# A change to a kernel

A Trainium2 kernel in raw Bass. Each change is traced through the code before it is run; then its result is given, and at the end why.

## The inputs

From the reference program:

~~~python
D_MODEL = 1024
BATCH = 1
SEQ = 256
DEPTH = 2
HEAD_DIM = 64
D_MIX = D_MODEL
POOL_WIDTH = D_MIX // 4
POOL_WINDOWS = (2, 4, 8, 16)
POOL_GROUP = POOL_WIDTH // len(POOL_WINDOWS)
MOBA_WIDTH = D_MIX // 4
MOBA_HEADS = MOBA_WIDTH // HEAD_DIM
MOBA_BLOCK = 256
MOBA_TOPK = 3
MOBA_QCHUNK = 32
DIL_WIDTH = D_MIX // 4
DIL_HEADS = DIL_WIDTH // HEAD_DIM
DILATIONS = ((128, 1), (512, 4), (2048, 16))
CONV_WIDTH = D_MIX - POOL_WIDTH - MOBA_WIDTH - DIL_WIDTH
CONV_KERNEL = 31
ROPE_THETA = 500000.0
ROPE_DIMS = HEAD_DIM // 4
D_FF = 2816
RMS_EPS = 1e-6
LN_EPS = 1e-5
NEG_INF = -1e30
OFF_POOL = 0
OFF_MOBA = OFF_POOL + POOL_WIDTH
OFF_DIL = OFF_MOBA + 3 * MOBA_WIDTH
OFF_CONV = OFF_DIL + 3 * DIL_WIDTH
D_IN = OFF_CONV + 2 * CONV_WIDTH
GRID_W = 64
CTX_LEN = 256
EPS = 1e-6
NEG_INF_2 = -1e30
MIX_WIDTH = D_MODEL
A_GROUPS = 4
A_CHUNK = 128
A_WIDTH = MIX_WIDTH // 2
A_GDIM = A_WIDTH // A_GROUPS
B_HEADS = 8
B_WIDTH = MIX_WIDTH - A_WIDTH
B_HDIM = B_WIDTH // B_HEADS
def setup_inputs(seed=0):
    out = dict(first_inputs(seed))
    for name, value in second_inputs(seed + 1).items():
        if name != "x":
            out[name + "_2"] = value
    return out
def setup_inputs(seed=0):
    import zlib
    import numpy as np
    out = dict(_drawn_inputs(seed))
    spreads = {}
    factors = {'conv_b': 6.396,
     'conv_ln_b': 8.0,
     'a_b_s_2': 3.235,
     'a_v_g_2': 5.624,
     'b_rpb_2': 6.343,
     'c_q_g_2': 8.0,
     'c_k_g_2': 8.0,
     'conv_b_2': 5.417}
    for name, (base, spread) in spreads.items():
        noise = np.random.default_rng([zlib.crc32(name.encode()), seed]).standard_normal(out[name].shape)
        drawn = base * np.exp(spread * noise) if base else spread * noise
        out[name] = __import__('jax').numpy.asarray(drawn.astype(out[name].dtype))
    for name, factor in factors.items():
        out[name] = (out[name] * factor).astype(out[name].dtype)
    return out
~~~

## The kernel

This version passes the check below. Parts that the changes do not touch are left out, as marked.

~~~python
from contextlib import ExitStack
import numpy as np
import concourse.bass as bass
from concourse import mybir
F = mybir.dt.float32
R = mybir.dt.float32r
I32 = mybir.dt.int32
ACT = mybir.ActivationFunctionType
ALU = mybir.AluOpType
AX = mybir.AxisListType.X
MUL, ADD, SUB = ALU.mult, ALU.add, ALU.subtract
DEPTH = 2
NF = 22
SLOTS = 3
NEG = -1e30
C_ALL = {"ident": 128, "mean1024": 128, "mean256": 128, "headcols": 2, "rope1": 128, "rope2": 128, "invf": 1, "pick": 2}
C_ONE = {"causal": 512, "dilated": 512, "invcnt": 512, "pool_w": 512}
C_TWO = {"cos2": 256, "sin2": 256, "near": 256, "a_b_s": 512, "a_v_g": 512, "a_w_s": 512}
VECS = {"eps6": 1, "eps5": 1, "ffn1_norm": 16, "mix_norm": 16, "ffn2_norm": 16, "final_norm": 8, "pool_scale": 4,
        "conv_w": 124, "conv_b": 4, "conv_ln_g": 4, "conv_ln_b": 4, "norm_g": 128, "b_ada": 192, "c": 16,
        "q_g": 1, "k_g": 1, "conv_w_2": 264, "conv_b_2": 88}
def columns(names):
    at, out = 0, {}
    for n, k in names.items():
        out[n] = (at, k)
        at += k
    return out, at
class Signal:
    def __init__(self, sem, step):
        self.sem, self.step, self.count, self.at, self.known = sem, step, 0, {}, False
    def tick(self, key):
        self.count += self.step
        self.also(key)
        return self.sem, self.step
    def also(self, key):
        if not self.known:
            self.at[key] = self.count
    def __getitem__(self, key):
        return self.sem, self.at[key] if self.known else self.at.get(key, 0)
class Counting:
    def any(self, *args, **kw):
        return self
    wait_ge = then_inc = matmul = transpose = activation = tensor_copy = tensor_tensor = any
    tensor_scalar = scalar_tensor_tensor = tensor_reduce = reciprocal = memset = any
# ... lines 45 to 52 stand in the diff
    for l in range(DEPTH):
        for f in ("ffn1", "ffn2"):
            for j in range(11):
                out += [(f"{f}_gate", 11 * l + j), (f"{f}_up", 11 * l + j)]
            out += [(f"{f}_down", 11 * l + j) for j in range(11)]
            if f == "ffn1":
                out += [("w_in", 9 * l + j) for j in (7, 8, 0, 4, 5, 6, 1, 2, 3)]
                out += [("w_out", 4 * l + j) for j in range(4)]
    for l in range(DEPTH):
        if l == 0:
            out += [("w_in_ab", j) for j in (2, 3, 0, 1, 4, 5, 6, 7, 8, 9)]
            out += [("w_out_ab", j) for j in range(4)]
        else:
            out += [("w_qkv", j) for j in (0, 1, 4, 2, 3, 5)]
            out += [("w_out_c", j) for j in range(4)]
        for j in range(11):
            out += [("w_up", 22 * l + j), ("w_up", 22 * l + 11 + j)]
        out += [("w_down", 11 * l + j) for j in range(11)]
    return out
def program(nc, a, out):
    with ExitStack() as ctx:
        def sb(name, shape, dt=F):
            return ctx.enter_context(nc.sbuf_tensor("s_" + name, shape, dt))
        raw = sb("raw", [128, SLOTS, 2048])
        wh = sb("wh", [128, SLOTS, 2048], R)
        wl = sb("wl", [128, SLOTS, 2048], R)
        X = sb("X", [128, 2, 8, 256])
        xx = sb("xx", [128, 2, 8, 512], R)
        xh, xl = xx[:, 0, :, :], xx[:, 1, :, :]
        big = sb("big", [128, 11264])
        hh = sb("hh", [128, 2, 512], R)
        hl = sb("hl", [128, 2, 512], R)
        tmp = sb("tmp", [128, 6, 512])
        aux = sb("aux", [128, 2, 512])
        ropes = sb("ropes", [128, 2, 256])
        ca_at, ca_n = columns(C_ALL)
        c1_at, c1_n = columns(C_ONE)
        c2_at, c2_n = columns(C_TWO)
        v_at, v_n = columns(VECS)
        ca = sb("ca", [128, ca_n])
        cb = sb("cb", [128, max(c1_n, c2_n)])
        vec = sb("vec", [128, v_n])
        st = sb("st", [128, 8, 16])
        mod = sb("mod", [128, 2, 48, 2])
        pick = sb("pick", [128, 26])
        ones = pick[:, 24:26]
        tiny = sb("tiny", [128, 1])
        rcol = sb("rcol", [128, 8])
        hcol = sb("hcol", [128, 48])
        bcol = sb("bcol", [128, 2, 24])
        ps = [ctx.enter_context(nc.psum_tensor(f"ps{i}", [128, 512], F)) for i in range(8)]
        signals = []
        def signal(name, step=1):
            signals.append(Signal(ctx.enter_context(nc.semaphore("s_" + name)), step))
            return signals[-1]
        vec_in, ca_in, pos_in = (signal(n, 16) for n in ("vec_in", "ca_in", "pos_in"))
        norm_in, x_in = signal("norm_in", 16), [signal(f"x_in{i}", 16) for i in range(2)]
        first_raw = [signal(f"first_raw{i}", 16) for i in range(2)]
        cb_in, ctx_in, out_done = (signal(n, 16) for n in ("cb_in", "ctx_in", "out_done"))
        raw_in = [signal(f"raw_in{i}", 16) for i in range(SLOTS)]
        ada_in = [signal(f"ada_in{i}", 16) for i in range(2)]
        bias_in = [signal(f"bias_in{i}", 16) for i in range(4)]
        product = signal("product")
        w_high, x_high, squared, rooted = (signal(n) for n in ("w_high", "x_high", "squared", "rooted"))
        gated, copied, exped, turned = (signal(n) for n in ("gated", "copied", "exped", "turned"))
        half, shifted, gain_row, table = (signal(n) for n in ("half", "shifted", "gain_row", "table"))
# ... lines 119 to 126 left out
        rows_in, rows_summed, columns_out = signal("rows_in", 16), signal("rows_summed"), signal("columns_out")
        multiplied, folded = signal("multiplied"), signal("folded")
# ... lines 129 to 153 left out
        unit = {nj: u for u, nj in enumerate(order)}
        four = unit["ffn2_down", 11]
        place, taken_from, given_to, last, now = [], [], {}, {}, -1
        for u, (name, j) in enumerate(order):
# ... lines 158 to 196 left out
        before = {("mix", 0): ("ffn1", 0), ("ffn2", 0): ("mix", 0), ("ffn1", 1): ("ffn2", 0), ("mix", 1): ("ffn1", 1),
                  ("ffn2", 1): ("mix", 1), ("final", 0, 0): ("ffn2", 1)}
# ... lines 199 to 204 left out
        qk = {n: big[:, 1084 + 512 * i:1596 + 512 * i] for i, n in enumerate(("qd", "kd", "qm", "km"))}
        vs = {n: big[:, 3132 + 512 * i:3644 + 512 * i].rearrange("p (a f) -> p a f", f=256)
              for i, n in enumerate(("vd", "vm"))}
# ... lines 208 to 211 left out
        cpad = big[:, 10816:11248].rearrange("p (k n) -> p k n", k=8)
        rows = X[:, 1, :, :]
        def row_sum(f):
            i = (f - 32) % 4 if f < 36 else (f - 36) % 3
            return big[:, 9728 + 256 * i:9984 + 256 * i]
# ... lines 217 to 296 left out
        class Attention:
# ... lines 298 to 308 left out
            def last_of(self, p):
                return max(u for u, (n, _) in enumerate(self.units) if n == p)
# ... lines 311 to 398 left out
        def tensor(pe):
# ... lines 400 to 413 left out
            def chunks(u, banks, keys, N, x_waits=None, k_major=False, lo=0, aside={}, at=None, last=True):
# ... lines 415 to 419 left out
                steps = [(k, c) for k in range(8) for c in range(2)] if k_major else \
                    [(k, c) for c in range(2) for k in range(8)]
                for n, (k, c) in enumerate(steps):
# ... lines 423 to 435 left out
            def halves(u, banks, key, x_waits=None, aside={}):
# ... lines 437 to 439 left out
                steps = [(k, c) for k in range(8) for c in range(2)] if x_waits or u == 1 else \
                    [(k, c) for c in range(2) for k in range(8)]
                for n, (k, c) in enumerate(steps):
# ... lines 443 to 455 left out
            def tokens(u, banks, keys, tiles, x_waits=None, together=False, aside={}, last=True, source=None):
                pe.wait_ge(*w_low[u])
                if together:
                    claim(banks[0])
                    steps = [(k, i) for k in range(8) for i in range(2)]
                else:
                    steps = [(k, i) for i in range(len(tiles)) for k in range(8)]
                for n, (k, i) in enumerate(steps):
# ... lines 464 to 488 left out
            def fill():
# ... lines 490 to 492 left out
                if f == 0:
                    pe.wait_ge(*gated["c"])
# ... lines 495 to 498 left out
                for k in range(8):
                    rows = slice(32 * (k % 4), 32 * (k % 4) + 32)
                    m = mm(ps[7][rows, 256:512], cpad[:, k, 22 - 2 * i:54 - 2 * i], w[:, k, :], i == 0 and k < 4,
                           i == 11 and k >= 4)
                m.then_inc(*product.tick(("fill", f)))
            def row_sums(fs):
                pe.wait_ge(*rows_summed[fs[-1]])
                pe.wait_ge(*cleared["ones"])
                claim(6)
                for i, f in enumerate(fs):
                    for c in range(2):
                        m = mm(ps[6][:, 4 * i + 2 * c:4 * i + 2 * c + 2], row_sum(f)[:, 128 * c:128 * c + 128], ones,
                               i + c == 0, True)
                m.then_inc(*product.tick(("row sums", fs[-1])))
                freed[6] = columns_out[fs[-1]]
# ... lines 514 to 528 left out
            def conv_down(s, l, streams, aside={}):
                steps = [(j, q) for j in range(9) for q in streams] + [(j, q) for q in streams for j in (9, 10)]
                for n, (j, q) in enumerate(steps):
# ... lines 532 to 536 left out
                    for i, (f, b) in enumerate(todo):
# ... lines 538 to 554 left out
            def gains(key, banks):
                for h, b in enumerate(banks):
# ... lines 557 to 603 left out
            def turns_beside(s):
                if s == ("ffn1", 0):
# ... lines 606 to 609 left out
            def down_tokens(s, name, l, then, aside):
# ... lines 611 to 619 left out
                for n in range(10):
                    pe.wait_ge(*w_low[unit[name, 11 * l + n]])
                    pe.wait_ge(*x_low[s, "h", n])
                    for f in range(2):
                        if f and n in aside:
                            aside[n]()
                        if f and 11 + n in SUMS_AT[s]:
                            row_sums(SUMS_AT[s][11 + n])
# ... lines 628 to 643 left out
            def ffn(tag, l, then, aside={}):
                s = (tag, l)
                x_waits = [[x_low[s, "x", k]] for k in range(8)]
                for j in range(11):
                    if s == ("ffn2", 1) and j == 10:
                        ada_columns(2)
                    for i, part in enumerate(("gate", "up")):
                        first = j + i == 0
                        beside = turns_beside(s) if first else {(12 if s == ("ffn1", 0) else 4): lambda: roots(s, 6)} if j == 0 else {}
                        banks = ffn_banks[(2 * j + i) % 3]
                        halves(unit[f"{tag}_{part}", 11 * l + j], banks, (s, part, j), x_waits if first else None, beside)
                        for c, b in enumerate(banks):
# ... lines 656 to 658 left out
                    if j in SUMS_AT[s]:
                        row_sums(SUMS_AT[s][j])
# ... lines 661 to 698 left out
            def unit_scores(A, u):
                for j, (q, off, n) in enumerate(A.parts(u)):
# ... lines 701 to 742 left out
            def mixer(l):
# ... lines 744 to 779 left out
                def back():
# ... lines 781 to 788 left out
                    freed[b] = gated[s, "ln", 1]
# ... lines 790 to 812 left out
                for j in range(4):
                    b = at["out", j]
                    tokens(unit["w_out", 4 * l + j], [b], [(s, "out", j)], (0, 1), None if j else [[w] for w in mix_in],
                           not j, {8: lambda j=j: turn(("ffn2", l), j - 1)} if j else {8: back, 12: fill}, source=mix_at)
                    freed[b] = resid[s, j]
            def out_proj(l, name, streams, x_waits, aside):
                order_ = [(0, q) for q in streams] + [(j, q) for q in streams for j in (1, 2, 3)]
                for n, (j, q) in enumerate(order_):
# ... lines 821 to 824 left out
            def even():
# ... lines 826 to 831 left out
                freed[0] = gated["even", "va", 2, 1]
                tokens(u[3], [1], [("even", "va", 3, 1)], (2, 3), None, True, last=False)
                freed[1] = gated["even", "va", 3, 1]
# ... lines 835 to 838 left out
                freed[4] = gated["even", "va", 2, 0]
                tokens(u[3], [5], [("even", "va", 3, 0)], (0, 1), None, True)
                freed[5] = gated["even", "va", 3, 0]
                chunks(u[0], [2, 3], [("even", "u", 0, 0), ("even", "u", 0, 1)], 256, None, True, 0, at=(0, False))
                def project(j, banks, after):
                    chunks(u[j], banks, [("even", "u", j, 0), ("even", "u", j, 1)], 512)
                    for c, b in enumerate(banks):
# ... lines 846 to 854 left out
                freed[2], freed[3] = gated["even", "u", 0, 0], gated["even", "u", 0, 1]
                project(1, [6, 7], [gated["even", "u", 1, c] for c in range(2)])
# ... lines 857 to 879 left out
            def conv_ffn(l, streams, first_aside, aside, down_aside):
# ... lines 881 to 887 left out
                for n, q in enumerate(streams):
# ... lines 889 to 896 left out
                for i in range(2):
                    for c, b in enumerate(first_banks[i]):
                        freed[b] = tapped[s, i, 0, c]
                for j in range(1, 11):
                    for i in range(2):
                        bs = banks()
                        chunks(unit["w_up", 22 * l + 11 * i + j], bs, [(s, "up", i, j, c) for c in range(len(bs))], N)
                        for c, b in enumerate(bs):
# ... lines 905 to 987 left out
            for l in range(DEPTH):
                ffn("ffn1", l, ("mix", l))
                mixer(l)
                if l == 0:
                    ffn("ffn2", l, ("ffn1", 1))
                else:
                    ffn("ffn2", l, None, {2: lambda: stat(C, 3, 5, summed[C]), 3: lambda: spread(C, 4, 6, normed[C, 3]),
# ... lines 995 to 1020 left out
        def scalar(act):
# ... lines 1022 to 1079 left out
            def enter_first(s):
# ... lines 1081 to 1099 left out
                act.wait_ge(*cleared["cpad"])
                act.activation(cpad[:, :, 22:24], v("c", 0, 16).rearrange("p (k s) -> p k s", s=2), ACT.Silu).then_inc(
                    *gated.tick("c"))
# ... lines 1103 to 1108 left out
            def ffn(tag, l, aside={}, beside_down={}):
# ... lines 1110 to 1112 left out
                for j in range(11):
# ... lines 1114 to 1120 left out
                    act.activation(T(j % 2), T(j % 2), ACT.Silu).then_inc(*gated.tick((s, j)))
# ... lines 1122 to 1125 left out
                for n in range(11):
# ... lines 1127 to 1130 left out
                    if n and (n < 10 or s == ("ffn2", 1)):
# ... lines 1132 to 1164 left out
            def unit_exps(A, u):
                for i, hd in A.pair_of(u):
# ... lines 1167 to 1169 left out
                    for j, (q, off, n) in enumerate(A.parts(u)):
# ... lines 1171 to 1194 left out
            def mixer(l):
# ... lines 1196 to 1212 left out
                act.activation(T(4), T(4), ACT.Sigmoid).then_inc(*gated.tick((s, "g")))
# ... lines 1214 to 1257 left out
                for c in range(2):
                    act.wait_ge(*product[s, "back"])
                    act.activation(T(2)[:, 256 * c:256 * c + 256], ps[at["back"]][:, 256 * c:256 * c + 256], ACT.Silu,
                                   bias=v("conv_ln_b", 2 * l + c), scale=v("conv_ln_g", 2 * l + c)).then_inc(
                                       *gated.tick((s, "ln", c)))
                for c in range(2):
                    act.wait_ge(*gated[s, "ln", c])
# ... lines 1265 to 1268 left out
                s2 = ("ffn2", l)
# ... lines 1270 to 1293 left out
            def ctx_squares():
                C = ("pre", 0, 1)
                act.wait_ge(*modulated[0])
                act.wait_ge(*hidden[("ffn2", 1), 10])
# ... lines 1298 to 1312 left out
            def gains(key, banks):
                for h, b in enumerate(banks):
# ... lines 1315 to 1354 left out
            def even():
# ... lines 1356 to 1367 left out
                for j in (2, 3):
                    for n in range(2):
                        act.wait_ge(*product["even", "va", j, n])
                        act.activation(VA[:, 2 * n:2 * n + 2, 256 * (j - 2):256 * (j - 2) + 256],
                                       pair(ps[{0: 4, 1: 0}[n] + j - 2][:, :]), ACT.Gelu_apprx_tanh).then_inc(
                                           *gated.tick(("even", "va", j, n)))
                for j, banks in ((0, (2, 3)), (1, (6, 7))):
                    for c in range(2):
                        act.wait_ge(*product["even", "u", j, c])
                        act.activation(Ue[:, 2 * j + c, :], ps[banks[c]][:, :], ACT.Gelu_apprx_tanh).then_inc(
                            *gated.tick(("even", "u", j, c)))
# ... lines 1379 to 1432 left out
            def conv_ffn(l, streams, aside, chain):
# ... lines 1434 to 1439 left out
                def middle(i, j, bs):
                    for c, b in enumerate(bs):
# ... lines 1442 to 1451 left out
                def silu(j):
                    for c in range(ns):
                        t = conv_tile(ns, 1, j, c)
                        act.wait_ge(*tapped[s, 1, j, c])
                        act.activation(T(t), T(t), ACT.Silu).then_inc(*gated.tick((s, j, c)))
# ... lines 1457 to 1478 left out
                for n, (j, q) in enumerate(order_):
# ... lines 1480 to 1483 left out
                    if not chain(n, ahead):
# ... lines 1485 to 1567 left out
            enter_first(("ffn1", 0))
            ffn("ffn1", 0, {4: lambda: sines(1), 7: lambda: sines(0)})
            enter(("mix", 0))
            mixer(0)
            ffn("ffn2", 0)
            enter(("ffn1", 1))
            ffn("ffn1", 1)
            enter(("mix", 1))
            mixer(1)
            ffn("ffn2", 1, {}, {1: ctx_squares, 2: ctx_root} | {
# ... lines 1578 to 1605 left out
        def vector(dve):
# ... lines 1607 to 1613 left out
            def add_squares(key, b, acc, t):
# ... lines 1615 to 1617 left out
                dve.tensor_tensor(acc, acc, t, ADD).then_inc(*summed.tick((key, b)))
# ... lines 1619 to 1624 left out
                                      MUL).then_inc(*scaled.tick((key, "diag")))
            def x_low_parts(s, p):
                for c in range(2):
                    dve.wait_ge(*x_high[s, p])
                    dve.scalar_tensor_tensor(out=xl[:, 2 * p + c, 0:256], in0=ps[p][:, 256 * c:256 * c + 256],
                                             scalar=gain(s, 2 * p + c), in1=f32(xh[:, 2 * p + c, 0:256]), op0=MUL,
                                             op1=SUB).then_inc(*x_low.tick((s, "x", 2 * p + c)))
            def residual(s, b):
                dve.wait_ge(*product[s, "down", b])
                dve.scalar_tensor_tensor(out=piece(b), in0=ps[b][:, :], scalar=Rh[:, b % 2:b % 2 + 1], in1=piece(b),
                                         op0=MUL, op1=ADD).then_inc(*resid.tick((s, b)))
            def sums(s):
                dve.wait_ge(*squared[s, 3])
                dve.tensor_tensor(ss, sq[:, 0:2], sq[:, 2:4], ADD).then_inc(*summed.tick(s))
            def roots(s):
                dve.wait_ge(*rooted[s])
                dve.reciprocal(Rc, sd).then_inc(*scaled.tick((s, "r")))
                dve.wait_ge(*scaled[s, "r"])
                dve.tensor_scalar(Rh, Rc, 0.5, None, MUL).then_inc(*scaled.tick((s, "half")))
                for t in range(2):
                    dve.tensor_scalar(T(4)[:, 128 * t:128 * t + 128], const("ident"), Rc[:, t:t + 1], 256.0, MUL,
                                      MUL).then_inc(*scaled.tick((s, "diag")))
            def enter(s):
                tag, l = prev = before[s]
                residual(prev, 0)
                residual(prev, 1)
                residual(prev, 2)
                x_low_parts(s, 0)
                x_low_parts(s, 1)
                residual(prev, 3)
                sums(s)
                x_low_parts(s, 2)
                x_low_parts(s, 3)
                roots(s)
                low_after(unit[f"{tag}_down", 11 * l + 9])
                low_after(unit[f"{tag}_down", 11 * l + 10])
            def low_half(u, i):
                at = slice(1024 * i, 1024 * i + 1024)
                dve.wait_ge(*w_high[u if i else ("first half", u)])
                dve.tensor_tensor(wl[:, u, at], raw[:, u, at], f32(wh[:, u, at]), SUB).then_inc(
                    *w_low.tick(u if i else ("first half", u)))
            def enter_first(s):
                for i in range(2):
                    for k in range(4 * i, 4 * i + 4):
                        dve.wait_ge(*x_high[s, k])
                        dve.scalar_tensor_tensor(out=xl[:, k, 0:256], in0=X[:, 1, k, :], scalar=gain(s, k),
                                                 in1=f32(xh[:, k, 0:256]), op0=MUL, op1=SUB).then_inc(
                                                     *x_low.tick((s, "x", k)))
                    low_half(0, i)
                for i in range(2):
                    low_half(1, i)
                sums(s)
                dve.wait_ge(*ca_in[0])
                dve.wait_ge(*vec_in[0])
                roots(s)
                low_part(2)
                low_part(3)
            def hid_low(s, n, hid, j, q):
                dve.wait_ge(*x_high[s, "h", n])
                dve.tensor_tensor(pair(hl[:, n % 2, :]), hid[:, 2 * j:2 * j + 2, 256 * q:256 * q + 256],
                                  f32(pair(hh[:, n % 2, :])), SUB).then_inc(*x_low.tick((s, "h", n)))
            def add_up(s, part, j, i, t):
                for c, b in enumerate(ffn_banks[(2 * j + i) % 3]):
                    dve.wait_ge(*product[s, part, j, c])
                    dve.tensor_reduce(t[:, 256 * c:256 * c + 256], ps[b][:, :].rearrange("p (s t) -> p t s", s=2), AX,
                                      ADD).then_inc(*added.tick((s, part, j, c)))
# ... lines 1691 to 1696 stand in the diff
                    if j == 10:
                        hid_low(s, 0, hid, 0, 0)
                        hid_low(s, 1, hid, 1, 0)
                    u = unit[f"{tag}_gate", 11 * l + j]
                    if j >= 2:
                        dve.wait_ge(*hidden[s, j - 2])
                    add_up(s, "gate", j, 0, T(j % 2))
                    dve.wait_ge(*copied[s, "roots"])
# ... lines 1705 to 1716 stand in the diff
                    if n >= 1 and n + 1 < 11:
                        hid_low(s, n + 1, hid, n + 1, 0)
                    if n >= 8 and n in beside_down:
                        beside_down[n]()
                    if n and (n < 10 or s == ("ffn2", 1)):
# ... lines 1722 to 1729 stand in the diff
                dve.tensor_copy(mod[:, 1, a:a + n, :], ps[6][:, 0:2 * n].rearrange("p (c s) -> p c s", s=2)).then_inc(
                    *columns_out.tick(fs[-1]))
            ang, kk, rr = aux[:, 0, 0:256], aux[:, 1, 0:256], aux[:, 0, 256:512]
            def angles_done(i, key=0):
                i.then_inc(*angle.tick(key))
                dve.wait_ge(angle.sem, angle.count)
            def angles():
                dve.wait_ge(*pos_in[0])
                angles_done(dve.tensor_copy(kk, ropes[:, 0, :].bitcast(I32)))
                angles_done(dve.tensor_scalar(ang, kk, const("invf"), None, MUL))
            def whole_turns(shift):
                MAGIC = 12582912.0
                angles_done(dve.tensor_scalar(kk, ang, float(1 / (2 * np.pi)), shift, MUL, ADD))
                angles_done(dve.tensor_scalar(kk, kk, MAGIC, None, ADD))
                angles_done(dve.tensor_scalar(kk, kk, -MAGIC, None, ADD))
            def remainders(which):
                C1, C2 = 6.28125, 1015 / 2.0 ** 19
                C3 = float(np.float32(2 * np.pi - C1 - C2))
                if not which:
                    dve.wait_ge(*copied["sin", 1])
                angles_done(dve.scalar_tensor_tensor(out=rr, in0=kk, scalar=-C1, in1=ang, op0=MUL, op1=ADD))
                angles_done(dve.scalar_tensor_tensor(out=rr, in0=kk, scalar=-C2, in1=rr, op0=MUL, op1=ADD))
                angles_done(dve.scalar_tensor_tensor(out=rr, in0=kk, scalar=-C3, in1=rr, op0=MUL, op1=ADD))
                if not which:
                    angles_done(dve.tensor_scalar(rr, rr, float(np.pi / 2), None, ADD))
                angles_done(dve.tensor_scalar(rr, rr, 3.1415925, -3.1415925, ALU.min, ALU.max), ("sin", which))
            def rope_pair(x, m, t, b, dst, cos, sin, t2, final):
                dve.wait_ge(*product[m])
                dve.tensor_tensor(pair(t2), pair(ps[b][:, :]), both(sin), MUL).then_inc(*roped.tick((*x, "sin")))
                dve.tensor_tensor(pair(dst), pair(t), both(cos), MUL).then_inc(*roped.tick((*x, "cos")))
                dve.wait_ge(*roped[(*x, "cos")])
                dve.tensor_tensor(dst, dst, t2, ADD).then_inc(*roped.tick(final))
            def masks(H, p):
                for h, hd in H.pair_of(p):
                    for q in range(2):
                        if hd["mask"]:
                            e, S = H.e(h, q, hd["W"][q]), H.score(h, q)
                            for lo, hi, mk in hd["mask"](q):
                                dve.wait_ge(*product[H.name, "s", h, q if H.banks2(h) else 1])
                                for w in hd["mask_in"]:
                                    dve.wait_ge(*w)
                                if h >= len(H.E):
                                    dve.wait_ge(*product[H.name, "t", h - len(H.E), 1])
                                if mk is None:
                                    i = dve.tensor_scalar(e[:, lo:hi], S[:, lo:hi], 0.125, None, MUL)
                                else:
                                    i = dve.scalar_tensor_tensor(out=e[:, lo:hi], in0=S[:, lo:hi], scalar=0.125, in1=mk,
                                                                 op0=MUL, op1=ADD)
                                i.then_inc(*masked.tick((H.name, h, q)))
                    for q in range(2):
                        c = cols(2 * h + q)
                        if hd["mask"]:
                            dve.wait_ge(*masked[H.name, h, q])
                            src = H.e(h, q, hd["W"][q])
                        else:
                            dve.wait_ge(*product[H.name, "s", h, q if H.banks2(h) else 1])
                            src = H.score(h, q)
                        dve.tensor_reduce(c[:, 0:1], src, AX, ALU.max, negate=True).then_inc(
                            *row_max.tick((H.name, h, q)))
                    if not hd["mask"]:
                        for q in range(2):
                            c = cols(2 * h + q)
                            dve.wait_ge(row_max.sem, row_max.count)
                            dve.tensor_scalar(c[:, 0:1], c[:, 0:1], 0.125, None, MUL).then_inc(
                                *row_max.tick((H.name, h, q)))
            def over_sums(H, p):
# ... lines 1796 to 1803 left out
            def unit_maxima(A, u):
                for i, hd in A.pair_of(u):
                    S, parts = ps[A.bank(u, i)], A.parts(u)
                    dve.wait_ge(*product[A.name, "s", u, i])
                    if hd["mask"]:
                        for w in hd["mask_in"]:
                            dve.wait_ge(*w)
                        dve.tensor_tensor(S[:, 0:256], S[:, 0:256], hd["mask"](parts[0][0]), ADD).then_inc(
# ... lines 1812 to 1818 left out
            def unit_divide(A, u):
# ... lines 1820 to 1824 left out
                for i, hd in A.pair_of(u):
                    for j, (q, off, w) in enumerate(A.parts(u)):
# ... lines 1827 to 1836 left out
            def mixer(l):
# ... lines 1838 to 1856 left out
                dve.wait_ge(*gated[s, "g"])
# ... lines 1858 to 1861 left out
                def conv(n):
                    for k, c in taps[:n]:
                        wk = v("conv_w", 62 * l + 2 * k + c)
                        src = hc[:, c, k:k + 256]
                        if k == 0:
                            dve.wait_ge(*mixed[s, "h"])
                            dve.wait_ge(*cleared["hc", l])
                            i = dve.tensor_scalar(yc[:, c, :], src, wk, v("conv_b", 2 * l + c), MUL, ADD)
                        else:
                            dve.wait_ge(*tapped[s, k - 1, c])
                            i = dve.scalar_tensor_tensor(out=yc[:, c, :], in0=src, scalar=wk, in1=yc[:, c, :], op0=MUL,
                                                         op1=ADD)
# ... lines 1874 to 1878 left out
                def windows():
# ... lines 1880 to 1883 left out
                    dve.tensor_tensor(W1[:, :, 1:272], U[:, :, 1:272], U[:, :, 0:271], ADD).then_inc(*mixed.tick((s, "w2")))
                    conv(1)
                    dve.wait_ge(*mixed[s, "w2"])
                    dve.tensor_tensor(W2[:, 1, 3:272], W1[:, 1, 3:272], W1[:, 1, 1:270], ADD).then_inc(
                        *mixed.tick((s, "w4", 1)))
                    dve.tensor_tensor(W2[z, 0, 3:272], W1[z, 0, 3:272], W1[z, 0, 1:270], ADD).then_inc(
# ... lines 1890 to 1892 left out
                    dve.tensor_tensor(W1[:, 1, 7:272], W2[:, 1, 7:272], W2[:, 1, 3:268], ADD).then_inc(*mixed.tick((s, "w8")))
                    conv(1)
                    dve.wait_ge(*mixed[s, "w8"])
                    dve.tensor_tensor(W2[z, 1, 15:272], W1[z, 1, 15:272], W1[z, 1, 7:264], ADD).then_inc(
# ... lines 1897 to 1969 left out
                s2 = ("ffn2", l)
                for j in range(4):
                    dve.wait_ge(*product[s, "out", j])
                    dve.tensor_tensor(Xt[:, :, 256 * j:256 * j + 256], pair(ps[at["out", j]][:, :]),
                                      Xt[:, :, 256 * j:256 * j + 256], ADD).then_inc(*resid.tick((s, j)))
# ... lines 1975 to 1977 left out
                sums(s2)
# ... lines 1979 to 1981 left out
            def modulation(l):
# ... lines 1983 to 1985 left out
                dve.tensor_tensor(flat[:, 0:n], ps[7][:, 96 * l:96 * l + n], v("b_ada", 96 * l, n), ADD).then_inc(
                    *modulated.tick((l, "sum")))
                if l:
                    dve.wait_ge(*columns_out[47])
                    dve.tensor_tensor(flat[:, n:96], flat[:, n:96], v("b_ada", 96 + n, 96 - n), ADD).then_inc(
                        *modulated.tick((l, "sum")))
                g = v("norm_g", 64 * l, 64).rearrange("p (f k s) -> p f k s", k=8, s=2)
                for n, (c, f) in enumerate(((1, 0), (2, 1), (4, 2), (5, 3))):
                    src = mod[:, l, 8 * c:8 * c + 8, :]
                    dve.wait_ge(*modulated[l, "sum"])
                    if n % 2 == 0:
                        i = dve.scalar_tensor_tensor(out=src, in0=src, scalar=1.0, in1=g[:, f], op0=ADD, op1=MUL)
# ... lines 1998 to 2015 left out
            def chain_sums(key, acc, tiles):
                for b in range(1, 4):
                    add_squares(key, b, T(acc), T(tiles[b]))
# ... lines 2019 to 2032 left out
            def bound_evict(B, b, bank):
# ... lines 2034 to 2036 left out
                if B[0] == "m":
                    rows = gain_rows[B][b // 2][:, 256 * (b % 2):256 * (b % 2) + 256]
                    i = dve.tensor_tensor(Ys[q][:, :, 256 * b:256 * b + 256], pair(ps[bank][:, :]), both(rows), MUL)
# ... lines 2040 to 2042 left out
            def bound_sum(B, n):
# ... lines 2044 to 2048 left out
                dve.tensor_reduce(bound(q, ("sum", n)), m, AX, ADD).then_inc(*summed.tick((B, n)))
# ... lines 2050 to 2054 left out
            def bound_resid(B):
                q = B[2]
                bound_over(B, 0)
                for b in range(4):
                    dve.wait_ge(*y_out[B, 3])
                    dve.scalar_tensor_tensor(out=half_of(Xs[q], b), in0=half_of(Ys[q], b),
                                             scalar=bound(q, ("over", 0))[:, b % 2:b % 2 + 1], in1=half_of(Xs[q], b),
                                             op0=MUL, op1=ADD).then_inc(*resid.tick((*B, b)))
# ... lines 2063 to 2070 left out
            def bound_low(B, mods, *ps_):
                q = B[2]
                for p in ps_:
# ... lines 2074 to 2076 left out
                    for c in range(2):
                        A, S = mods(2 * p + c, q)
                        dve.wait_ge(*x_high[norm_of(B), p])
                        dve.tensor_scalar(t[:, 256 * c:256 * c + 256], ps[turn_bank[B][p]][:, 256 * c:256 * c + 256],
                                          A, S, MUL, ADD).then_inc(*shifted_low.tick((norm_of(B), p)))
# ... lines 2082 to 2089 left out
            def even():
                H = even_heads()
                for b in range(4):
                    residual(("ffn2", 1), b)
                sums(F0)
# ... lines 2095 to 2109 left out
                for t in range(4):
                    src, c = VA[:, t, :], cols(t)
                    for j in (2, 3):
                        dve.wait_ge(*gated["even", "va", j, t // 2])
# ... lines 2114 to 2124 left out
                for g, b in ((0, 4), (1, 5), (2, 0), (3, 3)):
# ... lines 2126 to 2129 left out
                    dve.tensor_tensor(t.rearrange("p (n i) -> p n i", i=128),
                                      ps[b][:, :].rearrange("p (n i) -> p n i", i=128),
                                      bs[:, g, :].unsqueeze(1).to_broadcast([128, 4, 128]), ADD).then_inc(
                                          *mixed.tick(("even", "gate", g)))
                    dve.wait_ge(*mixed["even", "gate", g])
                    dve.wait_ge(*gated["even", "u", g // 2, g % 2])
# ... lines 2136 to 2171 left out
            def conv_ffn(l, streams, aside, chain):
# ... lines 2173 to 2178 left out
                def sides(i, j, bs):
                    for c, b in enumerate(bs):
                        P3, T3 = pair(ps[b][:, :]), pair(T(conv_tile(ns, i, j, c)))
                        subs = [(c, slice(0, 2))] if ns == 2 else [(n, slice(n, n + 1)) for n in range(2)]
                        for k, sl in subs:
                            f = 132 * l + 22 * i + 2 * j + k
                            dve.wait_ge(*shifted[s, i, j, c, subs[-1][0]])
                            dve.scalar_tensor_tensor(out=T3[:, sl, 1:256], in0=P3[:, sl, 0:255], scalar=v("conv_w_2", f),
                                                     in1=T3[:, sl, 1:256], op0=MUL, op1=ADD).then_inc(
                                                         *tapped.tick((s, i, j, c, "left", k)))
                        for k, sl in subs:
                            f = 132 * l + 88 + 22 * i + 2 * j + k
                            dve.wait_ge(*tapped[s, i, j, c, "left", k])
                            dve.scalar_tensor_tensor(out=T3[:, sl, 0:255], in0=P3[:, sl, 1:256], scalar=v("conv_w_2", f),
                                                     in1=T3[:, sl, 0:255], op0=MUL, op1=ADD).then_inc(
                                                         *tapped.tick((s, i, j, c)))
                def multiply(j):
                    for c in range(ns):
                        dst = (hid[:, 2 * j + c:2 * j + c + 1, :] if ns == 2 else hid[:, 2 * j:2 * j + 2, :])
                        dve.wait_ge(*gated[s, j, c])
# ... lines 2199 to 2223 left out
                for n, (j, q) in enumerate(order_):
# ... lines 2225 to 2227 left out
                    if not chain(n, ahead):
# ... lines 2229 to 2231 left out
            def odd():
# ... lines 2233 to 2264 left out
                def turn_k(n):
# ... lines 2266 to 2270 left out
                    dve.tensor_tensor(Ko[:, n, 0:256], Ko[:, n, 0:256], T(5)[:, at], ADD).then_inc(
# ... lines 2272 to 2303 left out
                low_after(u[5])
                B = ("m", 1, 0)
                for j in range(3):
                    bound_evict(B, j, j)
                    low_after(unit["w_out_c", j])
                bound_sum(B, 0)
                bound_evict(B, 3, 3)
                bound_resid(B)
                bound_norm(B)
                bound_low(B, pre_ffn(1), 0, 1, 2, 3)
                low_after(unit["w_out_c", 3])
            enter_first(("ffn1", 0))
            dve.tensor_reduce(pick[:, 0:24], const("ident").rearrange("p (g j) -> p j g", g=4)[:, 0:24, :], AX, ADD).then_inc(
                *picked.tick(0))
            ffn("ffn1", 0, {2: lambda: (angles(), whole_turns(0.0)), 3: lambda: remainders(1), 5: lambda: whole_turns(0.25), 6: lambda: remainders(0)})
            enter(("mix", 0))
            mixer(0)
            ffn("ffn2", 0)
            enter(("ffn1", 1))
            ffn("ffn1", 1)
            enter(("mix", 1))
            mixer(1)
            def final_gains():
                dve.wait_ge(*x_low[C, 3])
                gain_diagonals("final", 0, 1)
            ffn("ffn2", 1, {10: lambda: modulation(0)}, {0: lambda: modulation(1), 1: ctx_sums, 2: ctx_root} | {
                p + 3: lambda p=p: ctx_spread(p) for p in range(4)} | {8: final_gains})
            even()
            def chain0(n, ahead):
                if n == 19:
                    ahead()
                    for b in range(3):
                        bound_evict(("f", 0, 0), b, b)
                    bound_sum(("f", 0, 0), 0)
                    bound_evict(("f", 0, 0), 3, 3)
                elif n == 20:
                    bound_resid(("f", 0, 0))
                    ahead()
                    bound_norm(("f", 0, 0))
                return n in (19, 20)
            conv_ffn(0, (0, 1), {3: ("f", 0, 0), 5: ("f", 0, 1)}, chain0)
            odd()
            def chain1(n, ahead):
                pass
            conv_ffn(1, (0,), {}, chain1)
            O = ("f", 1, 0)
            for b in range(4):
                if b == 3:
                    bound_sum(O, 0)
                dve.wait_ge(*squared[O, "y", b])
                dve.tensor_copy(half_of(Ys[0], b), ps[b][:, :]).then_inc(*y_out.tick((O, b)))
            bound_over(O, 0)
            for b in range(4):
                dve.wait_ge(*y_out[O, b])
                dve.tensor_scalar(half_of(Ys[0], b), half_of(Ys[0], b), bound(0, ("over", 0))[:, b % 2:b % 2 + 1], None,
                                  MUL).then_inc(*normed.tick(("out", b)))
            for k in range(8):
                at = slice(256 * (k % 2), 256 * (k % 2) + 256)
                dve.wait_ge(*copied["out x", k // 2])
                dve.wait_ge(*product["out y", k // 2])
                dve.scalar_tensor_tensor(out=X[:, 1, k, :], in0=ps[k // 2][:, at], scalar=mcol(1, 5, k, 0),
                                         in1=X[:, 1, k, :], op0=MUL, op1=ADD).then_inc(
                                             *resid.tick(("out", k // 2)))
        def gpsimd(pool):
            pool.memset(cpad[:, :, :], 0.0).then_inc(*cleared.tick("cpad"))
            pool.memset(ones, 1.0).then_inc(*cleared.tick("ones"))
# ... lines 2370 to 2389 stand in the diff
            def sums(s, first=None):
                for w in first or ():
                    pool.wait_ge(*w)
                if first:
                    load_rows(min(SUMS_AT[s][min(SUMS_AT[s])]))
                for n in sorted(SUMS_AT[s]):
                    fs = SUMS_AT[s][n]
                    if fs[0] > 32:
                        pool.wait_ge(*product["row sums", fs[0] - 1])
                    sum_rows(fs)
            sums(("ffn1", 0), [product["tokens", 3], x_low[("ffn1", 0), "x", 7]])
            for l in range(DEPTH):
                pool.wait_ge(*cleared["u", 0] if l else cleared["ones"])
                pool.wait_ge(*product["row sums", 47 if l else 35])
                pool.wait_ge(*x_low[("ffn1", l), "h", 10])
                pool.memset(hc[:, :, 0:30], 0.0).then_inc(*cleared.tick(("hc", l)))
                pool.wait_ge(*cleared["hc", l])
                if l:
                    pool.wait_ge(*product[("mix", 0), "pool"])
                pool.memset(U[:, :, 0:16], 0.0).then_inc(*cleared.tick(("u", l)))
                if l == 0:
                    sums(("ffn2", 0), [product[("mix", 0), "t", 7, 1]])
                    sums(("ffn1", 1))
            pool.wait_ge(*cleared["u", 1])
            pool.wait_ge(*cb_in["two"])
            for h in range(8):
                pool.wait_ge(*bias_in[h % 4][h])
                if h:
                    pool.wait_ge(*biased[h - 1])
                t = pair(bias_at[h % 4])
                pool.tensor_tensor(t, t, both(two("near")), ADD).then_inc(*biased.tick(h))
        for f in (sync, tensor, scalar, vector, gpsimd):
            f(Counting())
        for x in signals:
            x.known, x.count = True, 0
        block = ctx.enter_context(nc.Block())
        block.tensor(tensor)
        block.scalar(scalar)
        block.vector(vector)
        block.gpsimd(gpsimd)
        block.sync(sync)
_NAMES = ["x", "positions", "ffn1_norm", "ffn1_gate", "ffn1_up", "ffn1_down", "mix_norm", "w_in", "pool_w",
          "pool_scale", "conv_w", "conv_b", "conv_ln_g", "conv_ln_b", "w_out", "ffn2_norm", "ffn2_gate", "ffn2_up",
          "ffn2_down", "final_norm", "c_2", "ctx_2", "c_ctx_2", "w_ada_2", "b_ada_2", "norm_g_2", "w_in_ab_2",
          "a_w_s_2", "a_b_s_2", "a_v_g_2", "b_rpb_2", "w_out_ab_2", "w_qkv_c_2", "c_q_g_2", "c_k_g_2", "w_out_c_2",
          "w_up_2", "conv_w_2", "conv_b_2", "w_down_2"]
def _constants():
    def swap(half, size):
        m = np.zeros((128, 128), np.float32)
        for o in range(128):
            d = o % 64
            if d < half:
                m[o + half, o] = -1.0
            elif d < size:
                m[o - half, o] = 1.0
        return m
    same = np.arange(128)[:, None] // 64 == np.arange(128)[None, :] // 64
    inv = 500000.0 ** (-np.arange(0, 16, 2) / 16)
    d = np.arange(128) % 64
    invf = np.where(d < 16, inv[d % 8], 0.0)[:, None]
    c_all = np.concatenate([np.eye(128), np.full((128, 128), 1 / 1024), np.full((128, 128), 1 / 256), same[:, 0:128:64] / 64,
                            swap(8, 16), swap(32, 64), invf, np.arange(128)[:, None] % 32 == np.arange(2)[None, :]],
                           axis=1)
    q = np.arange(256)[:, None]
    k = np.arange(256)[None, :]
# ... lines 2455 to 2476 left out
def _layout(i):
# ... lines 2478 to 2506 left out
    row = 2 * np.arange(2)[None, :, None] + (p // 64)[:, None, None]
    key = np.arange(256)[None, None, :]
    dr = key // 64 - row + 7
# ... lines 2510 to 2540 left out
~~~

## The check

Each version is built for the chip and then run in the instruction-level simulator with its race detector on. The run must end, and the outputs must be finite and agree with the reference within bounds. A version can fail by a data race, a semaphore race, a deadlock, NaN or inf, wrong values, a read of memory that it has not written, or a refusal by the build. The simulator fills memory that was never written with NaN and refuses most reads of bytes that still belong to an earlier tile.

## Change 1, to the kernel above

~~~diff
--- before.py
+++ after.py
@@ -45,8 +45,8 @@
     bn_stats = bn_aggr = dma_start = any
 ADA_AT = {("ffn1", 0): (2, 4, 6, 8, 10), ("ffn2", 0): (1, 3, 5, 7, 9, 10),
           ("ffn1", 1): (1, 3, 5, 7, 9, 10), ("ffn2", 1): (0, 2, 4, 6, 8)}
-SUMS_AT = {("ffn1", 0): {18: range(32, 36)}, ("ffn2", 0): {13: range(36, 39), 19: range(39, 42)},
-           ("ffn1", 1): {13: range(42, 45), 19: range(45, 48)}, ("ffn2", 1): {}}
+SUMS_AT = {("ffn1", 0): {14: range(32, 36)}, ("ffn2", 0): {6: range(36, 39), 15: range(39, 42)},
+           ("ffn1", 1): {6: range(42, 45), 15: range(45, 48)}, ("ffn2", 1): {}}
 LOADED = (33, 34, 35, 37, 38, 39, 40, 41, 42, 43, 44, 45, 46, 47)
 def weight_order():
     out = []
@@ -1691,6 +1691,11 @@
             def ffn(tag, l, aside={}, beside_down={}):
                 s = (tag, l)
                 hid = big[:, 0:NF * 256].rearrange("p (c t) -> p c t", t=256)
+                chain = sum_steps([f for t in sorted(SUMS_AT[s]) for f in SUMS_AT[s][t]])
+                start = 2 if s == ("ffn1", 0) else 0
+                def steps(n):
+                    for _ in range(n):
+                        next(chain, None)
                 for j in range(11):
                     if j in aside:
                         aside[j]()
@@ -1705,12 +1710,14 @@
                     dve.wait_ge(*added[s, "gate", j, 1])
                     dve.tensor_tensor(pair(T(j % 2)), pair(T(j % 2)), both(Rb), MUL).then_inc(*normed.tick((s, "g", j)))
                     low_after(u)
+                    steps(2 if j >= start else 0)
                     add_up(s, "up", j, 1, T(2 + j % 2))
                     dve.wait_ge(*gated[s, j])
                     dve.wait_ge(*added[s, "up", j, 1])
                     dve.tensor_tensor(hid[:, 2 * j:2 * j + 2, :], pair(T(j % 2)), pair(T(2 + j % 2)), MUL).then_inc(
                         *hidden.tick((s, j)))
                     low_after(u + 1)
+                    steps(2 if j >= start else 0)
                     if j in SUMS_AT[s]:
                         columns_done(SUMS_AT[s][j])
                 for n in range(11):
@@ -1722,8 +1729,25 @@
                         low_after(unit[f"{tag}_down", 11 * l + n - 1])
                     if n < 8 and n in beside_down:
                         beside_down[n]()
+                    steps(2)
                     if 11 + n in SUMS_AT[s]:
                         columns_done(SUMS_AT[s][11 + n])
+            def sum_steps(fs):
+                for f in fs:
+                    acc = row_sum(f)
+                    for k in range(8):
+                        c = cpad[:, k, 22:23]
+                        if k:
+                            dve.wait_ge(*multiplied[f, k - 1])
+                            i = dve.scalar_tensor_tensor(out=acc, in0=rows[:, k, :], scalar=c, in1=acc, op0=MUL, op1=ADD)
+                        else:
+                            dve.wait_ge(*gated["c"])
+                            dve.wait_ge(*rows_in[f])
+                            if f >= 36:
+                                dve.wait_ge(*product["row sums", (f - 36) // 3 * 3 + 35])
+                            i = dve.tensor_scalar(acc, rows[:, 0, :], c, None, MUL)
+                        i.then_inc(*(rows_summed.tick(f) if k == 7 else multiplied.tick((f, k))))
+                        yield
             def columns_done(fs):
                 a, n = 2 * fs[0] - 48, 2 * len(fs)
                 dve.wait_ge(*product["row sums", fs[-1]])
@@ -2370,20 +2394,7 @@
             def load_rows(f):
                 pool.dma_start(rows, a["w_ada"][f].rearrange("p (k n) -> p k n", k=8)).then_inc(*rows_in.tick(f))
             def sum_rows(fs):
-                pool.wait_ge(*gated["c"])
-                for n, f in enumerate(fs):
-                    pool.wait_ge(*rows_in[f])
-                    for k in range(8):
-                        pool.tensor_scalar(rows[:, k, :], rows[:, k, :], cpad[:, k, 22:23], None, MUL).then_inc(
-                            *multiplied.tick((f, k)))
-                    for k in (0, 4):
-                        pool.wait_ge(*multiplied[f, k + 3])
-                        pool.tensor_tensor(rows[:, k:k + 2, :], rows[:, k:k + 2, :], rows[:, k + 2:k + 4, :], ADD).then_inc(
-                            *folded.tick((f, k)))
-                    pool.wait_ge(*folded[f, 4])
-                    pool.tensor_tensor(rows[:, 0:2, :], rows[:, 0:2, :], rows[:, 4:6, :], ADD).then_inc(*folded.tick((f, 8)))
-                    pool.wait_ge(*folded[f, 8])
-                    pool.tensor_tensor(row_sum(f), rows[:, 0, :], rows[:, 1, :], ADD).then_inc(*rows_summed.tick(f))
+                for f in fs:
                     pool.wait_ge(*rows_summed[f])
                     if f + 1 in LOADED:
                         load_rows(f + 1)
~~~

### Trace

1. Hunks, in order.
   - `SUMS_AT` moves the row-sum points: ffn1/0 from 18 to 14; ffn2/0 and ffn1/1 from 13 and 19 to 6 and 15.
   - Vector `ffn` gains a generator `chain`, a `start` and a helper `steps`.
   - `steps(2)` is added twice per `j` and once per down index `n`.
   - `sum_steps` is new: Vector reads `rows` (`X[:, 1]`) and `cpad[:, k, 22:23]`, accumulates in `row_sum(f)` in `big`, and ticks `multiplied` and `rows_summed`.
   - GpSimd `sum_rows` loses its arithmetic and its waits on `gated["c"]`, `rows_in`, `multiplied` and `folded`. It keeps the wait on `rows_summed[f]` and the next load.

2. Does the generator emit every step before its consumer?
   - ffn1/0 has f=32..35, 8 steps each, 32 in all. With `start = 2` there are 4 per `j`, so j=2..9 emits exactly 32. `columns_done` comes at 11+3=14, later.
   - ffn2/0 has 24 steps for 36..38, emitted in j=0..5. `columns_done` for them is at j=6.
   - The 24 for 39..41 take 20 in j=6..10, 2 at n=0 and 2 at n=1. Their `columns_done` is at n=4.
   - ffn1/1 has the same counts for 42..47.
   - ffn2/1 has an empty list, and `next(chain, None)` does nothing.
   All sums are issued in time.

3. Are the removed GpSimd waits replaced?
   - At k=0 Vector has `dve.wait_ge(*gated["c"])` and `dve.wait_ge(*rows_in[f])`.
   - For f>=36 it also waits on `product["row sums", (f - 36) // 3 * 3 + 35]`: 35 for 36..38, 38 for 39..41, 41 for 42..44, 44 for 45..47. All four keys are ticked by `row_sums`, whose last f values are 35, 38, 41, 44 and 47.
   - `folded` now has no tick, and no printed line still waits on it; the left-out lines cannot be checked.

4. Is the accumulation ordered on Vector? The Trainium skill's VectorE page says a same-engine read after write is not safe by program order alone. Each k>=1 has `dve.wait_ge(*multiplied[f, k - 1])`, and k=0..6 tick those keys. k=7 ticks `rows_summed` instead, and the next f starts a different slice. For f=32 the counts run 1..7, for f=33 8..14, all from Vector only, so no other increment can meet the wait. The first access is `tensor_scalar(acc, ...)`, a write, so nothing unwritten is read.

5. Can a load overwrite `rows` while Vector reads? GpSimd waits on `rows_summed[f]` before `load_rows(f + 1)`. That tick is the k=7 completion, and every earlier read completed through the chain. Row 36 is not in `LOADED`; it is loaded by `sums(("ffn2", 0), [...])` after `product["row sums", 35]` in GpSimd's own order. Row 42 is loaded after `rows_summed[41]`. Only one row DMA is in flight, because `rows_summed[f]` implies `rows_in[f]`, so the multiples of 16 are unambiguous.

6. Can `row_sum` writes collide with TensorE reads or with other data? Slices are 256 wide from 9728; the last ends at 10752, below `cpad` at 10816, and `hid` ends at 5632. Reuse of slots 0..2 waits for the preceding group's `row sums` product. Other tenants are partly in left-out lines. However, Vector's first write follows `rows_in`, whose load follows the same `first` waits that preceded the old GpSimd writes, so no earlier ordering is lost. GpSimd's later `hc` and `U` memsets wait on `product["row sums", 35]` or `47`.

7. Does Vector wait for a product that needs Vector's later work? The critical place is j=6 of ffn2/0.
   - After gate 6, the 25th step is f=39, k=0, which waits on `product["row sums", 38]`.
   - TensorE issues that sum after both halves of j=6: gate, then up.
   - Up 6 uses `ffn_banks[(13) % 3]`, index 1. Its previous use is number 10, gate 5, already reduced.
   - `low_after(u)` for j=5 precedes this, so the weights of up 6, at least three units ahead, are prepared. The bodies are left out, but `low_part(3)` before unit 0 also shows the distance is not shorter.
   - `row_sums` then waits on `rows_summed[38]`, emitted at j=5.
   - Neither ffn2/0 nor ffn1/1 has 6 in `ADA_AT`.
   No dependence on Vector beyond the blocked step appears.

8. Could `claim(6)` wait for `added` of up 6, which Vector has not issued? That requires bank 6 to be in `ffn_banks[1]`. `roots(s, 6)` runs in the middle of `halves` of up 0, which accumulates in `ffn_banks[1]`. In the passing kernel bank 6 therefore cannot belong to that pair. Gate 6 is reduced before the steps. The remaining holder is the roots copy, which Vector waits for as `copied[s, "roots"]` at j=0, or `columns_out` of an earlier group. The suspected cycle does not form.

9. Down-phase cycle. At n=4 Vector has already issued `hid_low` up to h=5 and `low_after` of down 3, then waits in `columns_done`. TensorE at n=4 needs h 4 and the weights of down 4, both issued earlier. `rows_summed[41]` was done at n=1, and `columns_out[38]` was ticked at the end of j=6. n=3 in ffn1/0 is the same, one lower. `down_tokens` runs n in `range(10)` with `11 + n` tested, so 14 and 15 are reached.

10. First load against Vector at j=2 of ffn1/0. GpSimd waits on `product["tokens", 3]` and on x_low 7. The latter is issued in `enter_first`. The body issuing the former is left out; its name and `turns_beside` on the first gate unit suggest it precedes j=2. Later, `rows_in[36]` at ffn2/0 j=0 needs `x_low[("ffn1", 0), "h", 10]` and a mixer-0 transpose, both before ffn2/0.

11. Legality and values. All operands are fp32 SBUF, start at partition 0 and are 256 wide; the scalar is [128,1]. The sum over k=0..7 of row times c is the same sum in another association, so only rounding changes. `rows` resolves to the program-level view; the only printed rebinding on Vector is local to `bound_evict`.

12. Forecast: no fault found. The riskiest new access is the write of `row_sum(39)` at j=6, over slot 0 that TensorE still reads for f=36. It is closed by `dve.wait_ge(*product["row sums", (f - 36) // 3 * 3 + 35])`, and that wait is satisfiable because up 6 needs nothing Vector issues later. The residual risk lies in left-out lines. The version should pass.

Verdict before the run: it passes the check (chance of passing: 86 in 100).

### Result

The version passed the check.

## Why change 1 passed

A near version deadlocked:

~~~text
DeadlockException: Deadlock detected!
simulate(): machine quiescent with 10 timeline(s) still parked — deadlock:
  Core 0: DVE waits for PE, PE waits for DVE.
  Core 0: DVE is stuck at I-15763 (TensorScalarPtr, kernel.py:1748): s_product (Sem120) is 31 and must be >= 58. PE I-538 (Matmult, kernel.py:405) would add 1, but comes 16 instructions after I-522, where PE is stuck; 758 more instructions would add to it.
  Core 0: PE is stuck at I-522 (EventSemaphore, just before kernel.py:405): s_added (Sem142) is 18 and must be >= 19. DVE I-15767 (TensorReduce, kernel.py:1689) would add 1, but comes 2 instructions after I-15763, where DVE is stuck; 157 more instructions would add to it.
[cut]
~~~

From that version to this one:

~~~diff
--- before.py
+++ after.py
@@ -1744,6 +1744,6 @@
                             dve.wait_ge(*gated["c"])
                             dve.wait_ge(*rows_in[f])
-                            if f > 32:
-                                dve.wait_ge(*product["row sums", (35 if f < 39 else (f - 36) // 3 * 3 + 35)])
+                            if f >= 36:
+                                dve.wait_ge(*product["row sums", (f - 36) // 3 * 3 + 35])
                             i = dve.tensor_scalar(acc, rows[:, 0, :], c, None, MUL)
                         i.then_inc(*(rows_summed.tick(f) if k == 7 else multiplied.tick((f, k))))
~~~

The easiest place to break is the row-sum wait before the first step of each row sum: Vector now computes the sums in the middle of its own feed-forward stream, so a wait on a TensorE product that needs later Vector work closes a cycle. The line that avoids this is `if f >= 36:` with key `(f - 36) // 3 * 3 + 35`: each group waits only for the group before it. Rows 32 to 35 fill four different slices and wait for no row-sum product.

The near version used `if f > 32:`, so f=33 waited on `product["row sums", 35]`. With `start = 2` and four steps per j, f=33, k=0 is the ninth step, after gate 4. By then `added` stands at 2 × 9 halves = 18, the value in the message. DVE was stuck at a TensorScalarPtr, likely that `tensor_scalar`, with `s_product` at 31 and needing 58. PE needed `s_added` 19, which a DVE TensorReduce, likely of up 4, gives just after the stuck instruction. Moreover `row_sums` for 35 waits on `rows_summed[35]`, which Vector ticks only later in the same chain.

The deciding rule, from code and message: an engine's wait may not depend on its own later instructions. Here product 38 needs `rows_summed[38]`, already issued at j=5, and TensorE's way there through gate and up 6, for which step 7 found nothing that Vector issues later. A chip run: not run.

The trace in hindsight. The forecast was right. Steps 3 and 7 decided it: step 3 recounted the keys (35 for 36 to 38, 38 for 39 to 41, 41, 44), and step 7 ran the first such wait on a product of its own gate/up loop, f=39 after gate 6, and found nothing Vector must issue later. Step 6 named the reuse of slots but did not say that a wait for f=33 to 35 would lock; the near run shows that.

Step 7's three-unit distance and step 10's order of `product["tokens", 3]` rest on left-out bodies, and step 8 inferred the bank pair from the passing kernel. The result settles that none of these deadlocks in the simulator.

To carry over. When arithmetic moves onto an engine that also feeds the producer of its waits, check for each wait that the awaited product needs only what that engine has already issued; guard slot reuse with the preceding group's product, not the group's own.
